# A change to a kernel

A Trainium2 kernel in Tile. Each change is traced through the code before it is run; then its result is given, and at the end why.

## The inputs

From the reference program:

~~~python
D_MODEL = 1024
BATCH = 1
SEQ = 512
DEPTH = 2
N_EVEN = (DEPTH + 1) // 2
N_ODD = DEPTH // 2
GLA_HEADS = 4
GLA_DV = D_MODEL // (2 * GLA_HEADS)
GLA_DK = GLA_DV // 2
GLA_RANK = 16
GLA_GATE_NORM = 16.0
GLA_CHUNK = 16
HGRN_HEADS = 4
HGRN_DV = D_MODEL // (2 * HGRN_HEADS)
HGRN_DK = HGRN_DV // 2
HGRN_CHUNK = 16
HGRN_MIN_F = 1e-20
RET_HEADS = 4
RET_DK = D_MODEL // (2 * RET_HEADS)
RET_DV = (3 * D_MODEL) // (4 * RET_HEADS)
RET_CHUNK = 64
ROPE_BASE = 10000.0
S5_WIDTH = D_MODEL // 4
S5_GROUP_CH = 16
S5_GROUPS = S5_WIDTH // S5_GROUP_CH
S5_STATE = 64
FFN_DIM = ((8 * D_MODEL // 3 + 255) // 256) * 256
CONV_WIDTH = 3
EPS = 1e-6
EVEN_COLS = (GLA_HEADS * GLA_DK, GLA_HEADS * GLA_DK, GLA_HEADS * GLA_DV, GLA_HEADS * GLA_DV, GLA_RANK, GLA_RANK,
             HGRN_HEADS * HGRN_DK, HGRN_HEADS * HGRN_DK, HGRN_HEADS * HGRN_DK, HGRN_HEADS * HGRN_DV, HGRN_HEADS * HGRN_DV)
EVEN_IN = sum(EVEN_COLS)
ODD_IN = sum(ODD_COLS)
F32 = jnp.float32
~~~

The reference program's inputs, by name, type and shape:

~~~text
x: float32 [1, 512, 1024]
mix_norm_g: float32 [2, 1024]
ffn_norm_g: float32 [2, 1024]
final_norm_g: float32 [1024]
w_in_even: float32 [1, 1024, 3360]
w_out_even: float32 [1, 1024, 1024]
gla_wa2: float32 [1, 2, 16, 256]
gla_ba: float32 [1, 2, 256]
gla_norm_g: float32 [1, 512]
hgrn_lb_logits: float32 [2, 1, 256]
hgrn_norm_g: float32 [1, 512]
w_in_odd: float32 [1, 1024, 2816]
w_out_odd: float32 [1, 1024, 1024]
ret_norm_g: float32 [1, 768]
s5_lam_re: float32 [1, 2, 16, 64]
s5_lam_im: float32 [1, 2, 16, 64]
s5_log_dt: float32 [1, 2, 16]
s5_b_re: float32 [1, 16, 64, 16]
s5_b_im: float32 [1, 16, 64, 16]
s5_c_re: float32 [1, 16, 16, 64]
s5_c_im: float32 [1, 16, 16, 64]
s5_d: float32 [1, 256]
s5_glu_w: float32 [1, 256, 256]
s5_glu_b: float32 [1, 256]
ffn_w_up: float32 [2, 1024, 5632]
ffn_conv_w: float32 [2, 3, 5632]
ffn_conv_b: float32 [2, 5632]
ffn_w_down: float32 [2, 2816, 1024]
~~~

## The kernel

This version passes the check below. Parts that the changes do not touch are left out, as marked.

~~~python
# ... lines 1 to 3 stand in the diff
import concourse.bass as bass
import concourse.tile as tile
from concourse import mybir
from concourse.masks import make_identity
F32 = mybir.dt.float32
F32R = mybir.dt.float32r
I32 = mybir.dt.int32
AF = mybir.ActivationFunctionType
ALU = mybir.AluOpType
PSUM = bass.MemoryType.PSUM
S = 512
D = 1024
KD = D // 128
FF = 2816
MF = FF // 128
EPS = 1e-6
S5PAD = 48
W = {
# ... lines 22 to 36 left out
class Sched:
# ... lines 38 to 46 left out
    def chain(self, gen, wait=0.0):
        c = {"gen": gen, "t": self.now + wait, "cond": None, "done": False}
        self.chains.append(c)
        return c
    def prefetch(self):
        n = 0
        for j in self.jobs:
            for i, l in enumerate(j["loads"] if j else ()):
# ... lines 55 to 59 left out
    def step(self):
# ... lines 61 to 76 left out
        try:
            self.block = next(g)
# ... lines 79 to 82 left out
    def advance(self, c):
        try:
            v = next(c["gen"])
# ... lines 86 to 113 left out
class Net:
    def __init__(self, ctx, tc, I, out):
        self.tc, self.nc, self.I, self.out = tc, tc.nc, I, out
        nc = self.nc
        self.sch = Sched(self.chunk, 3)
# ... lines 119 to 121 left out
        self.small = ctx.enter_context(tc.tile_pool(name="small", bufs=1))
        self.small.tile([128, 48], F32, tag="pad1", name="pad1", bufs=1)
        self.dram = ctx.enter_context(
            tc.tile_pool(name="dram", bufs=1, space=bass.MemoryType.DRAM))
        self.ident = self.ctile([128, 128], "ident")
# ... lines 127 to 139 left out
    def stile(self, shape, tag, name, bufs=1):
        return self.small.tile(shape, F32, tag=tag, name=name, bufs=bufs)
# ... lines 142 to 146 left out
    def load_split(self, raw, shape, name):
# ... lines 148 to 152 left out
        eng = nc.vector
# ... lines 154 to 158 left out
    def mm(self, ps, a, b, start=True, stop=True, cost=None):
        self.nc.tensor.matmul(ps, a, b, start=start, stop=stop)
        r = b.dtype == F32R
        one = max(b.free_size() * (0.4167 if r else 0.8333) + 2.5, a.free_size() * 0.8333)
        self.sch.now += cost or one * (1 if r else 2)
# ... lines 164 to 167 left out
    def xmm(self, ps, ch, ks=range(KD)):
        for k in ks:
            self.mm3(ps, (ch[0][:, k, :], ch[1][:, k, :]), (self.xh[k], self.xl[k]),
                     k == 0, k == KD - 1)
            yield
    def norm_start(self, which, name):
        self.nw, self.nn, self.rbc, self.later = which, name, None, []
        self.xh, self.xl = [None] * KD, [None] * KD
        self.acc = self.actp.tile([128, S], F32, tag="nacc", name=f"nacc_{name}", bufs=1)
    def norm_sq(self, k, x):
# ... lines 178 to 180 left out
        else:
            sq = self.actp.tile([128, S], F32, tag="nsq", name=f"nsq_{self.nn}{k}", bufs=2)
            nc.scalar.activation(sq, x, AF.Square)
            eng = nc.vector if k == KD - 1 else nc.gpsimd
# ... lines 185 to 193 left out
        nc.scalar.activation(hi, x, AF.Copy, scale=g)
# ... lines 195 to 215 left out
    def norm_end(self, new_ps, wait=2800.0):
        col = self.colsum_rstd(self.acc, D, new_ps("cs_" + self.nn), self.nn)
        yield wait
        ps = new_ps("bc_" + self.nn)
# ... lines 220 to 222 left out
        self.rcol, self.rbc, self.rps = col, bc, ps
        for fn in self.later:
            fn()
    def scaled(self, fn):
        if self.rbc is None:
            self.later.append(fn)
        else:
            fn()
    def ffn(self, L, env, x, nxt, side=None, tail=None):
        tc, nc = self.tc, self.nc
        with ExitStack() as st:
            fp = st.enter_context(tc.tile_pool(name=f"ffn{L}", bufs=1, reuse_waits="tile"))
            pu = st.enter_context(
                tc.tile_pool(name=f"pu{L}", bufs=1, space=PSUM, reuse_waits="tile"))
            fq = st.enter_context(tc.tile_pool(name=f"ffu{L}", bufs=1, reuse_waits="tile"))
# ... lines 238 to 246 left out
            def up_evac(m, pss):
                cs = []
                for half in range(2):
                    j = m + MF * half
                    u = upad[(2 * m + half) % 4]
                    nc.vector.tensor_tensor(
                        out=u[:, 1 : S + 1], in0=pss[half], in1=self.rbc, op=ALU.mult)
                    c = fq.tile([128, S], F32, tag=f"c{half}", name=f"c{L}_{m}_{half}", bufs=2)
                    cw = self.convp[:, L, j, :]
                    nc.scalar.activation(
                        c, u[:, 1 : S + 1], AF.Identity, scale=cw[:, 1:2], bias=cw[:, 3:4])
                    for tap, o in ((0, 0), (2, 2)):
                        nc.vector.scalar_tensor_tensor(
                            out=c, in0=u[:, o : o + S], scalar=cw[:, tap : tap + 1], in1=c,
                            op0=ALU.mult, op1=ALU.add)
                    cs.append(c)
                sa = fq.tile([128, S], F32, tag="sa", name=f"sa{L}_{m}", bufs=2)
                nc.scalar.activation(sa, cs[0], AF.Silu)
                g = fq.tile([128, S], F32, tag="g", name=f"g{L}_{m}", bufs=2)
                nc.vector.tensor_tensor(out=g, in0=sa, in1=cs[1], op=ALU.mult)
                h = fp.tile([128, S], F32R, tag="gh", name=f"gh{L}_{m}", bufs=9)
                l = fp.tile([128, S], F32R, tag="gl", name=f"gl{L}_{m}", bufs=9)
                nc.scalar.activation(h, g, AF.Copy)
                nc.vector.tensor_tensor(out=l, in0=g, in1=h.bitcast(F32), op=ALU.subtract)
                gh[m], gl[m] = h, l
            def up(m, half, ch):
                ps = new_ps("up", f"pu{L}_{m}_{half}", 4)
                yield from self.xmm(ps, ch)
                pss[m, half] = ps
                if half:
                    pair = [pss.pop((m, h)) for h in range(2)]
                    self.scaled(lambda: up_evac(m, pair))
            def down(r, ks, *chs):
                ms = ROUNDS[r]
                late = len(ms) - (len(ks) > 1)
                pd = [new_ps("dn", f"pd{L}_{r}_{k}", 3) for k in ks]
                for part in (range(late), range(late, len(ms))):
                    for ch, ps in zip(chs, pd):
                        for i in part:
                            self.mm3(ps, (ch[0][:, i, :], ch[1][:, i, :]), (gh[ms[i]], gl[ms[i]]),
                                     i == 0, i == len(ms) - 1)
                            yield
                for k, ps in zip(ks, pd):
                    nc.vector.tensor_tensor(out=x[k], in0=ps, in1=x[k], op=ALU.add)
                    if r == len(ROUNDS) - 1:
                        nxt(k, x[k])
            def last(ks, *chs):
                ms = ROUNDS[-1]
                pd = [new_ps("dn", f"pl{L}_{k}", 3) for k in ks]
                for half in range(2):
                    c = slice(256 * half, 256 * half + 256)
                    for k, ch, ps in zip(ks, chs, pd):
                        for i, m in enumerate(ms):
                            self.mm3(ps[:, c], (ch[0][:, i, :], ch[1][:, i, :]),
                                     (gh[m][:, c], gl[m][:, c]), i == 0, i == len(ms) - 1)
                            yield
                        nc.vector.tensor_tensor(
                            out=x[k][:, c], in0=ps[:, c], in1=x[k][:, c], op=ALU.add)
                        tail(k, half, lambda n: new_ps("up", n, 4))
            pss = {}
            env.update(up=up, down=down, last=last)
            self.sch.chain(self.norm_end(lambda n: new_ps("sm", n, 1), W[f"f{L}_bc"]), W[f"f{L}_cs"])
            if side:
                self.sch.chain(side(lambda shape, n: pu.tile(
                    shape, F32, tag="sm", name=n, bufs=1)), 10000.0)
            self.sch.run()
    def ffn_jobs(self, L):
        env, J = {}, self.sch.job
        def up(m):
            for half in range(2):
                J(lambda ch, m=m, half=half: env["up"](m, half, ch),
                  [(self.I[f"w_up{L}"][m, half], (KD, 128), f"u{L}_{m}_{half}")])
        done = -1
        for r, ms in enumerate(ROUNDS):
            upto = min(ms[-1] + 1, MF - 1)
            for m in range(done + 1, upto + 1):
                up(m)
            done = upto
            groups = [[k] for k in range(KD)]
            if r == len(ROUNDS) - 1:
                groups[0:2] = [[0, 1]]
                if L:
                    groups[-3:] = [[5, 6, 7]]
            for ks in groups:
                J(lambda *chs, r=r, ks=ks: env["down"](r, ks, *chs) if len(ks) < 3 else env["last"](ks, *chs),
                  [(self.I[f"w_down{L}_{r}"][k], (len(ms), 128), f"d{L}_{r}_{k}") for k in ks])
        self.sch.barrier()
        return env
    def even(self):
        tc, nc, I = self.tc, self.nc, self.I
        V, G = nc.vector, nc.gpsimd
# ... lines 338 to 345 stand in the diff
            return pe.tile([128, S], F32, tag="pj", name=name, bufs=2)
        def hd_ps(shape, name):
            return pe.tile(shape, F32, tag="hd", name=name, bufs=3)
# ... lines 349 to 367 stand in the diff
        lb = self.stile([128, 4], "lb", "lb")
        oml = self.stile([128, 4], "oml", "oml")
        V.tensor_tensor(out=lb, in0=lbl, in1=lbl, op=ALU.subtract)
        nc.scalar.activation(lb, lb, AF.Exp)
        V.reciprocal(oml, lb)
        V.tensor_tensor(out=lb, in0=lb, in1=oml, op=ALU.mult)
# ... lines 374 to 384 stand in the diff
            for k in range(KD):
                self.mm3(ps[0:32], (ch[0][:, k, :], ch[1][:, k, :]), (self.xh[k], self.xl[k]),
                         k == 0, k == KD - 1)
# ... lines 388 to 516 stand in the diff
            self.sch.chain(attend(p), W[f"at{p}"])
        def j_v(g, s4, *chs):
            if chs:
                VV[g] = chs
            ps = pj_ps(f"v{g}_{s4}")
            sl = slice(128 * s4, 128 * s4 + 128)
            for k in range(KD):
                c = VV[g][k // 2]
                self.mm3(ps, (self.xh[k][:, sl], self.xl[k][:, sl]),
                         (c[0][:, k % 2, :], c[1][:, k % 2, :]), k == 0, k == KD - 1)
                yield
            v = self.actp.tile([128, S], F32, tag="xres", name=f"v{g}_{s4}", bufs=KD)
            nc.scalar.activation(v, ps, AF.Copy, scale=self.rcol[:, s4 : s4 + 1])
            VV[g, s4] = v
        def attend(p):
# ... lines 532 to 564 stand in the diff
            for e in range(2):
                u = 2 * p + e
# ... lines 567 to 574 stand in the diff
                V.tensor_reduce(out=ss, in_=sq, axis=mybir.AxisListType.X, op=ALU.add)
                col = self.rstd(ss, 128, 4, f"o{u}")
                o = et([128, 4, 128], "o", f"o{u}", 2)
                V.tensor_tensor(
                    out=o, in0=ps, in1=col.unsqueeze(2).to_broadcast([128, 4, 128]), op=ALU.mult)
                rest.append((u, o))
            att.add(p)
            for u, o in rest:
                yield W[f"cs{p}"]
                pt = sm_ps(f"oT{u}")
                for J in range(4):
                    nc.tensor.transpose(pt[:, 128 * J : 128 * J + 128], o[:, J, :], self.ident)
                    self.sch.now += 109
                o = o.rearrange("p a b -> p (a b)")
                if u not in RG:
                    nc.scalar.activation(o, pt, AF.Copy)
                    pt = o
                O[u] = (pt, o)
                finish(u)
        def j_gate(u, ch):
            ps = pj_ps(f"p_g{u}")
            yield from self.xmm(ps, ch)
            r = et([128, S], "r", f"r{u}", 2)
            V.tensor_tensor(out=r, in0=ps, in1=self.rbc, op=ALU.mult)
            nc.scalar.activation(r, r, AF.Silu)
            RG[u] = r
            finish(u)
        def finish(u):
            if u not in O or u not in RG:
                return
            (pt, o), r = O[u], RG[u]
            V.scalar_tensor_tensor(
                out=o, in0=pt, scalar=gn[:, u : u + 1], in1=r, op0=ALU.mult, op1=ALU.mult)
            if u < 4:
                hi = et([128, S], "yh", f"yh{u}", 4, F32R)
                lo = et([128, S], "yl", f"yl{u}", 4, F32R)
            else:
                hi = self.actp.tile([128, S], F32R, tag="xh", name=f"yh{u}", bufs=KD)
                lo = self.actp.tile([128, S], F32R, tag="xl", name=f"yl{u}", bufs=KD)
            nc.scalar.activation(hi, o, AF.Copy)
            V.tensor_tensor(out=lo, in0=o, in1=hi.bitcast(F32), op=ALU.subtract)
            Y[u] = (hi, lo)
            fin.add(u)
# ... lines 618 to 629 stand in the diff
                    for k in ks:
                        yield lambda k=k: k in Y
                        self.mm3(ps, (ch[0][:, k, :], ch[1][:, k, :]), Y[k],
                                 k == order[0], k == order[-1])
            for n, ps in zip(ns, pss):
                V.tensor_tensor(out=x[n], in0=ps, in1=x[n], op=ALU.add)
                if n == 0:
                    self.norm_start(1, "f0")
                self.norm_tile(n, x[n])
        J = self.sch.job
        J(j_lr, [(I["we_lr"], (KD, 32), "lr")])
        def jw(fn, args, src, name, cond=None):
            J(lambda ch: fn(*args, ch), [(src, (KD, 128), name)], cond)
        def jv(g):
            for s4 in range(4):
                J(lambda *c, s4=s4: j_v(g, s4, *c),
                  [(I["we_v"][g, i], (2, S), f"v{g}_{i}") for i in range(4)] if s4 == 0 else [])
# ... lines 647 to 658 stand in the diff
            {"v": jv, "g": jg, "h": jh}[o[0]](int(o[1]))
        for ns in ((0, 1, 2, 3), (4,), (5,), (6,), (7,)):
            J(lambda *c, ns=ns: j_out(ns, 6 if len(ns) > 1 else KD, *c),
              [(I["w_out0"][n], (KD, 128), f"wo0_{n}") for n in ns])
        self.sch.barrier()
        env = self.ffn_jobs(0)
        self.sch.chain(self.norm_end(sm_ps, W["m0_bc"]), W["m0_cs"])
        self.sch.run()
        st.close()
        return x, env
    def s5_params(self, new_ps):
        tc, nc, I = self.tc, self.nc, self.I
        V, G = nc.vector, nc.gpsimd
        sp = self.s5pool
        def T(shape, name, bufs=1, tag=None):
            return sp.tile(shape, F32, tag=tag or name, name=name, bufs=bufs)
        lam = T([128, 3, 16], "s5lam")
        tc.keep_in_program_order(nc.sync.dma_start(out=lam, in_=I["s5_lam"]))
        b = T([128, 2, 16, 16], "s5b", tag="s5zr")
        nc.sync.dma_start(out=b, in_=I["s5_b"])
        c = T([128, 2, 16, 16], "s5c")
        nc.sync.dma_start(out=c, in_=I["s5_c"])
        dsk = T([16, 16], "s5d")
        nc.sync.dma_start(out=dsk, in_=I["s5_d"])
        ec = T([128, 32], "s5e")
        T([128, S5PAD], "s5pad")
        G.memset(ec, float(np.e))
        tmp = T([128, 8, 32], "s5tmp")
        def tt(o, x, y, op, eng=V):
            ins = eng.tensor_tensor(out=o, in0=x, in1=y, op=op)
            if eng is G:
                tc.keep_in_program_order(ins)
        def cmul(o, x, y, t1, t2):
            for _ in spread(o, x, y, t1, t2, V, 0.0):
                pass
        def spread(o, x, y, t1, t2, eng, gap, conj=False):
            tt(t1, x[0], y[0], ALU.mult, eng)
            tt(t2, x[1], y[1], ALU.mult, eng)
            yield gap
            tt(o[0], t1, t2, ALU.add if conj else ALU.subtract, eng)
            tt(t1, x[0], y[1], ALU.mult, eng)
            yield gap
            tt(t2, x[1], y[0], ALU.mult, eng)
            tt(o[1], t1, t2, ALU.subtract if conj else ALU.add, eng)
            yield gap
        lr, li = lam[:, 0, :], lam[:, 1, :]
        tc.keep_in_program_order(
            V.tensor_scalar(out=lr, in0=lr, scalar1=-1e-4, scalar2=None, op0=ALU.min))
        dt = lam[:, 2, :]
        tt(dt, ec[:, 0:16], dt, ALU.pow, G)
        mag = T([128, 1, 16], "s5mag")
        tt(mag[:, 0, :], lr, dt, ALU.mult)
        tt(mag[:, 0, :], ec[:, 0:16], mag[:, 0, :], ALU.pow, G)
        rho8 = self.rho8
        r = T([128, 2, 16], "s5r")
        tc.keep_in_program_order(V.tensor_tensor(out=r[:, 0, :], in0=li, in1=dt, op=ALU.mult))
        V.tensor_scalar(out=r[:, 1, :], in0=r[:, 0, :], scalar1=8.0, scalar2=None, op0=ALU.mult)
        rf = r.rearrange("p a g -> p (a g)")
        t0, t1, t2, t3 = (tmp[:, j, :] for j in range(4))
        sn, cs = tmp[:, 4, :], tmp[:, 5, :]
# ... lines 719 to 723 left out
        V.tensor_scalar(out=t0, in0=rf, scalar1=float(1.0 / two_pi), scalar2=big, op0=ALU.mult, op1=ALU.add)
        V.tensor_scalar(out=t0, in0=t0, scalar1=-big, scalar2=None, op0=ALU.add)
        for cc in (c1, c2, c3):
            V.scalar_tensor_tensor(out=rf, in0=t0, scalar=-cc, in1=rf, op0=ALU.mult, op1=ALU.add)
        V.tensor_scalar(out=rf, in0=rf, scalar1=0.25, scalar2=None, op0=ALU.mult)
        tt(t0, rf, rf, ALU.mult)
        def poly(o, cf):
            V.tensor_scalar(out=o, in0=t0, scalar1=cf[-1], scalar2=cf[-2], op0=ALU.mult, op1=ALU.add)
            for q in cf[-3::-1]:
                tt(o, o, t0, ALU.mult)
                V.tensor_scalar(out=o, in0=o, scalar1=q, scalar2=None, op0=ALU.add)
        yield W["s5l"]
        poly(sn, [(-1.0) ** j / math.factorial(2 * j + 1) for j in range(6)])
        tt(sn, sn, rf, ALU.mult)
        yield W["s5l"]
        poly(cs, [(-1.0) ** j / math.factorial(2 * j) for j in range(7)])
        def norm1(cc, ss, t):
            tt(t, cc, cc, ALU.mult)
            w = tmp[:, 7, 0 : t.shape[-1]]
            tt(w, ss, ss, ALU.mult)
            tt(t, t, w, ALU.add)
            V.tensor_scalar(out=t, in0=t, scalar1=-0.5, scalar2=1.5, op0=ALU.mult, op1=ALU.add)
# ... lines 746 to 759 left out
        for _ in range(2):
# ... lines 761 to 776 left out
        V.tensor_scalar(out=nr, in0=ar, scalar1=-1.0, scalar2=None, op0=ALU.add)
# ... lines 778 to 813 left out
        for d in range(2):
            pp = slice(64 * d, 64 * d + 64)
            V.tensor_copy(bz[pp, :, :, 32 * d : 32 * d + 16], bb[pp])
        V.tensor_scalar(out=c[:, 1], in0=c[:, 1], scalar1=-1.0, scalar2=None, op0=ALU.mult)
# ... lines 818 to 836 left out
        for Q in range(4):
# ... lines 838 to 882 left out
    def odd(self, env):
        tc, nc, I = self.tc, self.nc, self.I
        V, G = nc.vector, nc.gpsimd
        st = ExitStack()
        op = st.enter_context(tc.tile_pool(name="odd", bufs=1, reuse_waits="tile"))
        po = st.enter_context(tc.tile_pool(name="po", bufs=1, space=PSUM, reuse_waits="tile"))
        def ot(shape, tag, name, bufs, dt=F32):
            return op.tile(shape, dt, tag=tag, name=name, bufs=bufs)
        def pj_ps(name):
            return po.tile([128, S], F32, tag="pj", name=name, bufs=2)
# ... lines 893 to 924 left out
        def s5():
# ... lines 926 to 1016 left out
            ch = [t.rearrange("p (i k w) -> p i k w", i=2, k=2) for t in split(raw, "gluw")]
# ... lines 1018 to 1071 left out
        def head(h):
# ... lines 1073 to 1075 left out
            A = []
            for J in range(4):
                sl = slice(128 * J, 128 * J + 128)
                ps = po.tile([128, S], F32, tag="sc", name=f"rs{h}_{J}", bufs=2)
# ... lines 1080 to 1149 left out
                           po.tile([128, S], F32, tag="sc", name=f"wo1_{n}", bufs=2))
# ... lines 1151 to 1169 left out
    def odd_jobs(self):
        env, I, J = {}, self.I, self.sch.job
        def jw(fn, args, src, name, cond=None):
            J(lambda ch: env[fn](*args, ch), [(src, (KD, 128), name)], cond)
# ... lines 1174 to 1197 left out
        for ns in ((0, 1, 2, 3), (4,), (5,), (6,), (7,)):
            J(lambda *c, ns=ns: env["out"](ns, 6 if len(ns) > 1 else KD, *c),
              [(I["w_out1"][n], (KD, 128), f"wo1_{n}") for n in ns])
        self.sch.barrier()
# ... lines 1202 to 1213 left out
    def start(self, acc2, sq2, warm):
        nc = self.nc
        for _ in range(10):
# ... lines 1217 to 1230 left out
        for k, x in enumerate(xs):
            if k % 2 == 0:
                self.norm_sq(k, x)
            else:
                t = acc2 if k == 1 else sq2
                nc.vector.tensor_tensor(out=t, in0=x, in1=x, op=ALU.mult)
                if k > 1:
                    nc.vector.tensor_tensor(out=acc2, in0=acc2, in1=sq2, op=ALU.add)
        nc.vector.tensor_tensor(out=self.acc, in0=self.acc, in1=acc2, op=ALU.add)
        return first, second
    def run(self):
# ... lines 1242 to 1250 left out
        with tc.tile_pool(name="s5p", bufs=1, reuse_waits="tile") as sp:
# ... lines 1252 to 1254 left out
        V, G = nc.vector, nc.gpsimd
        gain = lambda k: self.gains[:, 4, k : k + 1]
        def after1(k, xk):
# ... lines 1258 to 1261 left out
            nc.scalar.activation(xk, xk, AF.Copy, scale=gain(k))
        def tail(k, half, new_ps):
            c = slice(256 * half, 256 * half + 256)
            xk = x[k][:, c]
            sq = self.actp.tile([128, 256], F32, tag="nsq", name=f"nsq_fin{k}{half}", bufs=2)
            nc.scalar.activation(sq, xk, AF.Square)
            if k < KD - 1:
                V.tensor_tensor(out=self.acc[:, c], in0=self.acc[:, c], in1=sq, op=ALU.add)
                nc.scalar.activation(xk, xk, AF.Copy, scale=gain(k))
            else:
                self.sch.chain(finish(half, sq, new_ps), W["fin_cs"] * (1 - half))
        def finish(half, sq, new_ps):
            c = slice(256 * half, 256 * half + 256)
            ps = new_ps(f"cs_fin{half}")
            one = self.ones[:, 0:1]
            for i in range(2):
                p = slice(128 * i, 128 * i + 128)
                self.mm(ps[:, i : i + 1], self.acc[:, c][:, p], one, True, False)
                self.mm(ps[:, i : i + 1], sq[:, p], one, False, True)
            col = self.rstd(ps, D, 2, f"fin{half}")
            yield W["fin_bc"] * (1 - half)
            bc = new_ps(f"bc_fin{half}")
            self.rows(col, bc)
            bc = bc[:, 0:256]
            rb = self.actp.tile([128, 256], F32, tag="rstd", name=f"rstd_fin{half}", bufs=1)
            nc.scalar.activation(rb, bc, AF.Copy)
            V.scalar_tensor_tensor(
                out=x[7][:, c], in0=x[7][:, c], scalar=gain(7), in1=bc, op0=ALU.mult, op1=ALU.mult)
            for k in (4, 5, 6):
                G.tensor_tensor(out=x[k][:, c], in0=x[k][:, c], in1=rb, op=ALU.mult)
            for k in (0, 1, 2, 3):
                V.tensor_tensor(out=x[k][:, c], in0=x[k][:, c], in1=bc, op=ALU.mult)
            for i, k in enumerate((7, 0, 4, 1, 5, 2, 6, 3)):
                q = nc.scalar if half and i % 2 else nc.sync
# ... lines 1296 to 1298 left out
def layout(inp):
    f = np.ascontiguousarray
    a = {}
    col = lambda v: np.asarray(v).reshape(KD, 128).T
    a["gains"] = f(np.stack(
        [col(inp["mix_norm_g"][0]), col(inp["ffn_norm_g"][0]), col(inp["mix_norm_g"][1]),
         col(inp["ffn_norm_g"][1]), col(inp["final_norm_g"])], axis=1))
    cw = np.asarray(inp["ffn_conv_w"])
    cb = np.asarray(inp["ffn_conv_b"])
    cp = np.concatenate([cw, cb[:, None, :]], axis=1)
    a["convp"] = f(cp.reshape(2, 4, 44, 128).transpose(3, 0, 2, 1))
    a["xT"] = f(np.asarray(inp["x"])[0].T.reshape(KD, 128, S).transpose(1, 0, 2))
    for L in range(2):
        w = np.asarray(inp["ffn_w_up"][L]).reshape(KD, 128, 2, MF, 128)
        a[f"w_up{L}"] = f(w.transpose(3, 2, 1, 0, 4).reshape(MF, 2, 128, KD * 128))
        w = np.asarray(inp["ffn_w_down"][L]).reshape(MF, 128, 8, 128)
        for r, ms in enumerate(ROUNDS):
            a[f"w_down{L}_{r}"] = f(
                w[ms[0] : ms[-1] + 1].transpose(2, 1, 0, 3).reshape(8, 128, len(ms) * 128))
    w = np.asarray(inp["w_in_even"][0])
    cuts = np.cumsum([256, 256, 512, 512, 16, 16, 256, 256, 256, 512, 512])[:-1]
# ... lines 1320 to 1331 stand in the diff
    a["we_g"] = f(np.stack(
# ... lines 1333 to 1348 stand in the diff
    blk = lambda m, i: ntile(m[:, 128 * i : 128 * i + 128])
    a["wo_qk"] = f(np.stack([np.stack([blk(rq, h), blk(rk, h)]) for h in range(4)]))
    perm = np.arange(256).reshape(2, 8, 16).transpose(0, 2, 1).reshape(256)
    su = su[:, perm]
    a["wo_su"] = f(np.stack([blk(su, i) for i in range(2)]))
    a["wo_g"] = f(np.stack([blk(rg, i) for i in range(6)]))
    a["wo_v"] = f(rv.reshape(4, 2, 128, 2, 384).transpose(3, 0, 2, 1, 4).reshape(2, 4, 128, 768))
    wo = np.asarray(inp["w_out_odd"][0])
    wo = np.concatenate([wo[:768], wo[768:][perm]], axis=0)
    a["w_out1"] = f(np.stack([blk(wo, n) for n in range(KD)]))
    a["ret_gn"] = f(np.asarray(inp["ret_norm_g"][0]).reshape(6, 128).T)
    g = np.asarray(inp["s5_glu_w"][0])[perm][:, perm].reshape(2, 128, 2, 128)
    a["s5_glu_w"] = f(g.transpose(2, 1, 0, 3).reshape(2, 128, 256))
    a["s5_glu_b"] = f(np.asarray(inp["s5_glu_b"][0])[perm].reshape(2, 128).T)
    lam = [np.asarray(inp[n][0]).transpose(0, 2, 1).reshape(128, 16) for n in ("s5_lam_re", "s5_lam_im")]
    ldt = np.broadcast_to(np.asarray(inp["s5_log_dt"][0])[:, None, :], (2, 64, 16)).reshape(128, 16)
    a["s5_lam"] = f(np.stack(lam + [ldt], axis=1))
    dup = lambda m: np.concatenate([m, m], axis=0)
    a["s5_b"] = f(dup(np.stack(
        [np.asarray(inp[n][0]).transpose(1, 0, 2) for n in ("s5_b_re", "s5_b_im")], axis=1)))
    a["s5_c"] = f(dup(np.stack(
        [np.asarray(inp[n][0]).transpose(2, 0, 1) for n in ("s5_c_re", "s5_c_im")], axis=1)))
    a["s5_d"] = f(np.asarray(inp["s5_d"][0]).reshape(16, 16).T)
    a.update(tables())
    return a
def tables():
    t = {}
    inv = np.float32(10000.0) ** (-np.arange(64, dtype=np.float32) / np.float32(64))
    ang = np.arange(S, dtype=np.float32)[:, None] * inv[None, :].astype(np.float32)
    cos, sin = np.cos(ang).T, np.sin(ang).T
    t["rope"] = np.ascontiguousarray(np.stack(
        [np.concatenate([cos, cos]), np.concatenate([sin, -sin])], axis=1).astype(np.float32))
    d = np.arange(896)[None, :] - 384 - np.arange(128)[:, None]
    out = []
    for h in range(4):
        lf, lb = np.log1p(-(2.0 ** (-5.0 - h))), np.log1p(-(2.0 ** (-5.5 - h)))
        m = np.where(d >= 0, np.exp(lf * np.maximum(d, 0)), 0.0)
        m = m + np.where(d <= 0, np.exp(lb * np.maximum(-d, 0)), 0.0)
# ... lines 1387 to 1389 left out
def kernel(**inputs):
    import concourse.bacc as bacc
    from concourse.bass_utils import run_bass_kernel_spmd
# ... lines 1393 to 1404 left out
    return np.ascontiguousarray(got.transpose(1, 0, 2).reshape(D, S).T[None])
~~~

## The check

Each version is built for the chip and then run in the instruction-level simulator with its race detector on. The run must end, and the outputs must be finite and agree with the reference within bounds. A version can fail by a data race, a semaphore race, a deadlock, NaN or inf, wrong values, a read of memory that it has not written, or a refusal by the build. The simulator fills memory that was never written with NaN and refuses most reads of bytes that still belong to an earlier tile. Tile gives a tile its slot at its first write; tiles of one tag take their slots in the order in which the code first writes them, while other ready work may be reordered; a deadlock over slots is found when the kernel is built.

## Change 1, to the kernel above

~~~diff
--- before.py
+++ after.py
@@ -1,3 +1,4 @@
+import itertools
 import math
 from contextlib import ExitStack
 import numpy as np
@@ -338,8 +339,9 @@
         st = ExitStack()
         ep = st.enter_context(tc.tile_pool(name="even", bufs=1, reuse_waits="tile"))
         pe = st.enter_context(tc.tile_pool(name="pe", bufs=1, space=PSUM, reuse_waits="tile"))
-        LV = [1, 2, 4, 8, 16]
+        LV = [1, 2, 4, 8, 16, 32]
         S2 = 2 * S
+        KW, AW = S2 + 128, S2 + 8
         def et(shape, tag, name, bufs, dt=F32):
             return ep.tile(shape, dt, tag=tag, name=name, bufs=bufs)
         def pj_ps(name):
@@ -349,19 +351,16 @@
         def sm_ps(name):
             return pe.tile([128, S], F32, tag="sm", name=name, bufs=1)
         em = st.enter_context(tc.tile_pool(name="evenm", bufs=1, reuse_waits="tile"))
-        masks = em.tile([128, 5, 32], I32, tag="masks", name="masks", bufs=1)
+        masks = em.tile([128, 6, 64], I32, tag="masks", name="masks", bufs=1)
         ba = self.stile([128, 4], "ba", "ba")
         gn = self.stile([128, 8], "gn", "gn")
         wa = et([32, 4, 128], "wa", "wa", 1)
         G.memset(wa, 0.0)
         lbl = self.stile([128, 4], "lbl", "lbl")
-        qz = [et([128, S2], f"qz{i}", f"qz{i}", 1) for i in range(5)]
-        for i, t in enumerate(qz):
-            (V if i % 2 else G).memset(t, 0.0)
         first = self.start(et([128, S], "o", "acc2", 2), et([128, S], "o", "sq2", 2), sm_ps("warm"))
         for d in range(2):
             nc.sync.dma_start(
-                out=wa[16 * d : 16 * d + 16, :, 64 * d : 64 * d + 64], in_=I["gla_wa2"][d])
+                out=wa[16 * d : 16 * d + 16, d::2, :], in_=I["gla_wa2"][d])
         for t, n in ((ba, "gla_ba"), (lbl, "hgrn_lb"), (masks, "masks"), (gn, "even_gn"),
                      (self.convp, "convp")):
             nc.sync.dma_start(out=t, in_=I[n])
@@ -374,11 +373,12 @@
         V.tensor_tensor(out=lb, in0=lb, in1=lb, op=ALU.subtract)
         V.tensor_scalar(out=oml, in0=lb, scalar1=-1.0, scalar2=1.0, op0=ALU.mult, op1=ALU.add)
         P, AS, VV, O, RG, Y = {}, {}, {}, {}, {}, {}
+        two, turn = pe.tile([128, 2, S], F32, tag="sc", name="sc", bufs=1), itertools.count()
         lr = et([32, S], "r", "lr", 2)
         att, emitted, fin = set(), set(), set()
         def pair(p):
             if p not in P:
-                P[p] = [et([128, 2, S], n, f"{n}{p}", 2) for n in "qka"]
+                P[p] = [et([128, w], n, f"{n}{p}", 2) for n, w in (("q", S2), ("k", KW), ("a", AW))]
             return P[p]
         def j_lr(ch):
             ps = hd_ps([128, S], "p_lr")
@@ -388,129 +388,134 @@
                 yield
             self.scaled(lambda: V.tensor_tensor(
                 out=lr, in0=ps[0:32], in1=self.rbc[0:32], op=ALU.mult))
-        def j_qk(u, ch):
-            ps = pj_ps(f"p_qk{u}") if u < 2 else hd_ps([128, S], f"p_qk{u}")
+        def dirs(x):
+            return x[:, 0:S2].rearrange("p (d s) -> p d s", d=2)
+        def j_q(p, ch):
+            ps = pj_ps(f"p_q{p}")
             yield from self.xmm(ps, ch)
-            self.scaled(lambda: self.sch.chain(prep_gla(u, ps)))
-        def prep_gla(u, ps):
-            p, e = divmod(u, 2)
-            q, k, a = pair(p)
-            rbc = self.rbc
-            V.tensor_tensor(out=q[0:64, e], in0=ps[0:64], in1=rbc[0:64], op=ALU.mult)
-            V.scalar_tensor_tensor(
-                out=k[0:64, e], in0=ps[64:128], scalar=0.125, in1=rbc[64:128],
-                op0=ALU.mult, op1=ALU.mult)
-            V.tensor_tensor(out=q[64:128, e], in0=ps[0:64], in1=rbc[0:64], op=ALU.mult)
-            V.scalar_tensor_tensor(
-                out=k[64:128, e], in0=ps[64:128], scalar=0.125, in1=rbc[64:128],
-                op0=ALU.mult, op1=ALU.mult)
-            pz = hd_ps([128, S], f"z{u}")
-            self.mm(pz, wa[:, u, :], lr)
-            b = ba[:, u : u + 1]
-            t = et([128, S], "e", f"e{u}", 2)
-            nc.scalar.activation(t, pz, AF.Abs, bias=b)
-            V.tensor_scalar(
-                out=a[:, e], in0=pz, scalar1=b, scalar2=0.0, op0=ALU.add, op1=ALU.min)
-            nc.scalar.activation(t, t, AF.Exp, scale=-1.0)
-            nc.scalar.activation(t, t, AF.Ln, bias=1.0)
-            V.tensor_tensor(out=a[:, e], in0=a[:, e], in1=t, op=ALU.subtract)
-            if e:
-                nc.scalar.activation(a, a, AF.Exp, scale=1.0 / 16.0)
-                self.sch.chain(scores(p), W[f"sc{p}"])
+            q = dirs(pair(p)[0])
+            def evac():
+                V.tensor_tensor(out=q[:, 0], in0=ps, in1=self.rbc, op=ALU.mult)
+                nc.scalar.activation(q[:, 1], q[:, 0], AF.Copy)
+            self.scaled(evac)
+        def j_k(p, ch):
+            ps = pj_ps(f"p_k{p}") if p == 0 else hd_ps([128, S], f"p_k{p}")
+            yield from self.xmm(ps, ch)
+            k = dirs(pair(p)[1])
+            def evac():
+                V.scalar_tensor_tensor(
+                    out=k[:, 0], in0=ps, scalar=0.125, in1=self.rbc, op0=ALU.mult, op1=ALU.mult)
+                nc.scalar.activation(k[:, 1], k[:, 0], AF.Copy)
+                self.sch.chain(gates(p))
+            self.scaled(evac)
+        def gates(p):
+            af = pair(p)[2]
+            a = dirs(af)
+            for d in range(2):
+                i = 2 * p + d
+                pz = hd_ps([128, S], f"z{i}")
+                self.mm(pz, wa[:, i, :], lr)
+                b = ba[:, i : i + 1]
+                t = et([128, S], "e", f"e{i}", 2)
+                nc.scalar.activation(t, pz, AF.Abs, bias=b)
+                V.tensor_scalar(
+                    out=a[:, d], in0=pz, scalar1=b, scalar2=0.0, op0=ALU.add, op1=ALU.min)
+                nc.scalar.activation(t, t, AF.Exp, scale=-1.0)
+                nc.scalar.activation(t, t, AF.Ln, bias=1.0)
+                V.tensor_tensor(out=a[:, d], in0=a[:, d], in1=t, op=ALU.subtract)
+            nc.scalar.activation(af[:, 0:S2], af[:, 0:S2], AF.Exp, scale=1.0 / 16.0)
+            self.sch.chain(scores(p), W[f"sc{p}"])
             return
             yield
         def j_hq(p, ch):
             ps = pj_ps(f"p_hq{p}")
             yield from self.xmm(ps, ch)
-            q, k, a = pair(p)
+            q = dirs(pair(p)[0])
             tmp = et([128, S], "e", f"hq{p}", 2)
             V.tensor_tensor(out=tmp, in0=ps, in1=self.rbc, op=ALU.mult)
-            for e in range(2):
-                for o in (0, 64):
-                    nc.scalar.activation(q[o : o + 64, e], tmp[64 * e : 64 * e + 64], AF.Silu)
-        def j_hz(p, e, ch):
-            hh = 2 * (p - 2) + e
-            ps = pj_ps(f"p_hz{hh}")
+            for d in range(2):
+                nc.scalar.activation(q[:, d], tmp, AF.Silu)
+        def j_hz(p, d, ch):
+            i = 2 * (p - 2) + d
+            ps = pj_ps(f"p_hz{i}")
             yield from self.xmm(ps, ch)
-            q, k, a = pair(p)
-            z = et([128, S], "e", f"hz{hh}", 2)
+            q, k, a = (dirs(x) for x in pair(p))
+            z = et([128, S], "e", f"hz{i}", 2)
             V.tensor_tensor(out=z, in0=ps, in1=self.rbc, op=ALU.mult)
-            nc.scalar.activation(a[:, e], z, AF.Sigmoid)
-            nc.scalar.activation(k[:, e], z, AF.Sigmoid, scale=-1.0)
-            om = oml[:, hh : hh + 1]
-            V.tensor_scalar(out=a[:, e], in0=a[:, e], scalar1=om, scalar2=lb[:, hh : hh + 1],
+            nc.scalar.activation(a[:, d], z, AF.Sigmoid)
+            nc.scalar.activation(k[:, d], z, AF.Sigmoid, scale=-1.0)
+            om = oml[:, i : i + 1]
+            V.tensor_scalar(out=a[:, d], in0=a[:, d], scalar1=om, scalar2=lb[:, i : i + 1],
                             op0=ALU.mult, op1=ALU.add)
-            V.tensor_scalar(out=k[:, e], in0=k[:, e], scalar1=om, scalar2=None, op0=ALU.mult)
-            V.tensor_scalar(out=a[:, e], in0=a[:, e], scalar1=1e-20, scalar2=None, op0=ALU.max)
-            if e:
+            V.tensor_scalar(out=k[:, d], in0=k[:, d], scalar1=om, scalar2=None, op0=ALU.mult)
+            V.tensor_scalar(out=a[:, d], in0=a[:, d], scalar1=1e-20, scalar2=None, op0=ALU.max)
+            if d:
                 self.sch.chain(scores(p), W[f"sc{p}"])
+        def left_right(x, nb, h):
+            x = x[:, 0 : (2 * nb + 2) * h].rearrange("p (d m h) -> p d m h", d=2, h=h)
+            return x[:, :, 0:nb:2, :]
+        def right_left(x, nb, h):
+            x = x[:, h : (2 * nb - 1) * h].rearrange("p (d m h) -> p d m h", d=2, h=h)
+            return x[:, :, 0:nb-1:2, :]
         def scores(p):
             yield (lambda: p < 2 or p - 2 in att), 0.0
-            q, k, a = (x.rearrange("p u s -> p (u s)") for x in P[p])
-            t = et([128, S], f"t{p % 2}", f"t{p}", 1)
-            s = et([128, 8, 32], f"s{p % 2}", f"s{p}", 1)
-            A = et([128, 8, 128], "A", f"A{p}", 2)
-            def small(rhs, i):
-                ps = pe.tile([128, 8, 32], F32, tag="sc", name=f"sc{p}_{i}", bufs=2)
-                for J in range(8):
-                    for b in range(4):
-                        c = slice(128 * J + 32 * b, 128 * J + 32 * b + 32)
-                        self.mm(ps[32 * b : 32 * b + 32, J, :], k[:, c], rhs[:, c], cost=34)
+            q, k, a = P[p]
+            t = et([128, S + 8], f"t{p % 2}", f"t{p}", 1)
+            s = et([128, 2, 256], f"s{p % 2}", f"s{p}", 1)
+            s4 = s.rearrange("p e (J c) -> p e J c", c=64)
+            A = et([128, 2, 4, 128], "A", f"A{p}", 2)
+            def products(h):
+                half = 256 * (next(turn) % 2)
+                ps = two[:, :, half : half + 256].rearrange("p e (J c) -> p e J c", c=64)
+                for J in range(4):
+                    for d in range(2):
+                        for b in range(2):
+                            for e in range(2):
+                                r = slice(64 * e, 64 * e + 64)
+                                o = S * d + 128 * J + 64 * b
+                                out = ps[64 * b : 64 * b + 64, e, J, :]
+                                st, w = k[r, o : o + 64], q[r, o : o + 64]
+                                if h == 64:
+                                    if b == d:
+                                        o += 64 - 128 * d
+                                        self.mm(out, st, q[r, o : o + 64], cost=60)
+                                elif h == 0:
+                                    self.mm(out, st, w, d == 0, d == 1, cost=50)
+                                else:
+                                    half = lambda v: v.rearrange(
+                                        "p (n two h) -> p n two h", two=2, h=h)[:, :, 1 - d, :]
+                                    self.mm(half(out), st, half(w), cost=25)
                 return ps
-            psd = small(q, "d")
-            V.tensor_tensor(out=q, in0=q, in1=a, op=ALU.mult)
+            psd = products(0)
+            V.tensor_tensor(out=q, in0=q, in1=a[:, 0:S2], op=ALU.mult)
             T, h = a, 1
             while h <= 64:
-                n = S2 // (2 * h)
-                q3 = q.rearrange("p (n two h) -> p n two h", two=2, h=h)
-                k3 = k.rearrange("p (n two h) -> p n two h", two=2, h=h)
-                if h <= 16:
+                nb = S // h
+                n = nb // 2
+                if h == 1:
+                    nc.scalar.activation(s, psd.rearrange("p e J c -> p e (J c)"), AF.Copy)
+                yield W[f"lv{p}_0"] if h == 1 else W[f"lv{p}"]
+                ps = products(h)
+                for x, half, tt in (
+                        (right_left(q, nb, h), right_left, left_right(T, nb, 1)),
+                        (left_right(k, nb, h), left_right, right_left(T, nb, 1))):
+                    V.tensor_tensor(
+                        out=x, in0=x, in1=tt.to_broadcast([128, 2, n, h]), op=ALU.mult)
+                nT = (t if h in (1, 4, 16) else a) if h < 64 else self.stile([128, 8], "t128", f"t128_{p}", 2)
+                t2 = T[:, 0 : 4 * n].rearrange("p (n two) -> p n two", two=2)
+                V.tensor_tensor(out=nT[:, 0 : 2 * n], in0=t2[:, :, 0], in1=t2[:, :, 1], op=ALU.mult)
+                l, r = slice(0, 64), slice(64, 128)
+                if h <= 32:
                     i = LV.index(h)
-                    if p:
-                        yield (lambda: (p - 1, h) in emitted), 0.0
-                    z3 = qz[i].rearrange("p (n two h) -> p n two h", two=2, h=h)
-                    nc.scalar.activation(z3[0:64, :, 1, :], q3[0:64, :, 1, :], AF.Copy)
-                    nc.scalar.activation(z3[64:128, :, 0, :], q3[64:128, :, 0, :], AF.Copy)
-                if h == 1:
-                    V.tensor_copy(s, psd)
-                yield W[f"lv{p}_0"] if h == 1 else W[f"lv{p}"]
-                if h <= 16:
-                    ps = small(qz[i], i)
+                    V.copy_predicated(
+                        out=s4, mask=masks[:, i : i + 1, :].unsqueeze(1).to_broadcast([128, 2, 4, 64]),
+                        data=ps)
                 else:
-                    ps = pe.tile([128, 8, h], F32, tag="sc", name=f"L{p}_{h}", bufs=2)
-                    for J in range(8):
-                        for b in range(0, 128, 2 * h):
-                            l = slice(128 * J + b, 128 * J + b + h)
-                            r = slice(128 * J + b + h, 128 * J + b + 2 * h)
-                            self.mm(ps[b : b + h, J, :], k[0:64, l], q[0:64, r], cost=h * 1.2)
-                            self.mm(ps[b + h : b + 2 * h, J, :], k[64:128, r], q[64:128, l],
-                                    cost=h * 1.2)
-                emitted.add((p, h))
-                t2 = T.rearrange("p (n two) -> p n two", two=2)
-                tl, tr = t2[:, :, 0:1], t2[:, :, 1:2]
-                def upd(eng, x3, p0, half, tt):
-                    pp = slice(p0, p0 + 64)
-                    eng.tensor_tensor(
-                        out=x3[pp, :, half, :], in0=x3[pp, :, half, :],
-                        in1=tt[pp].to_broadcast([64, n, h]), op=ALU.mult)
-                upd(V, q3, 0, 1, tl)
-                upd(V, q3, 64, 0, tr)
-                upd(G, k3, 64, 1, tl)
-                upd(V, k3, 0, 0, tr)
-                nT = (t if h in (1, 4, 16) else a)[:, 0:n] if h < 64 else self.stile([128, 8], "t128", f"t128_{p}", 2)
-                V.tensor_tensor(out=nT, in0=t2[:, :, 0], in1=t2[:, :, 1], op=ALU.mult)
-                if h <= 16:
-                    V.copy_predicated(
-                        out=s, mask=masks[:, i : i + 1, :].to_broadcast([128, 8, 32]), data=ps)
-                else:
-                    for b in range(0, 128, 2 * h):
-                        l, r = slice(b, b + h), slice(b + h, b + 2 * h)
-                        nc.scalar.activation(A[l, :, r], ps[l], AF.Copy)
-                        nc.scalar.activation(A[r, :, l], ps[r], AF.Copy)
-                if h == 16:
-                    for b in range(0, 128, 32):
-                        c = slice(b, b + 32)
-                        V.tensor_copy(A[c, :, c], s[c])
+                    nc.scalar.activation(A[l, :, :, r], ps[l], AF.Copy)
+                    nc.scalar.activation(A[r, :, :, l], ps[r], AF.Copy)
+                if h == 32:
+                    nc.scalar.activation(A[l, :, :, l], s4[l], AF.Copy)
+                    nc.scalar.activation(A[r, :, :, r], s4[r], AF.Copy)
                 T = nT
                 h *= 2
             AS[p] = (A, T)
@@ -532,33 +537,34 @@
             g = p // 2
             yield (lambda: (g, 3) in VV), 0.0
             A, T = AS[p]
-            f, b = slice(0, 64), slice(64, 128)
-            Q = [P[p][0][:, e] for e in range(2)]
+            Q, K = (dirs(x) for x in P[p][0:2])
             hv = [slice(128 * (u % 4), 128 * (u % 4) + 128) for u in (2 * p, 2 * p + 1)]
+            heads = [slice(64 * e, 64 * e + 64) for e in range(2)]
+            steps = ((0, 1, 2), (3, 2, 1))
             kTs, Sis = [], []
-            for e in range(2):
-                k = P[p][1][:, e]
-                pk = hd_ps([128, 4, 128], f"kT{p}{e}")
-                for J in range(4):
-                    nc.tensor.transpose(pk[:, J, :], k[:, 128 * J : 128 * J + 128], self.ident)
+            for d in range(2):
+                pk = hd_ps([128, 4, 128], f"kT{p}{d}")
+                for J in steps[d]:
+                    nc.tensor.transpose(pk[:, J, :], K[:, d, 128 * J : 128 * J + 128], self.ident)
                     self.sch.now += 107
-                kT = et([128, 4, 128], "kT", f"kT{p}{e}", 2)
-                nc.scalar.activation(kT, pk, AF.Copy)
+                kT = et([128, 4, 128], "kT", f"kT{p}{d}", 2)
+                c = slice(d, d + 3)
+                nc.scalar.activation(kT[:, c], pk[:, c], AF.Copy)
                 kTs.append(kT)
             yield W[f"dS{p}"]
-            for e in range(2):
-                dS = hd_ps([128, 4, 128], f"dS{p}{e}")
-                for J in range(4):
-                    self.mm(dS[:, J, :], kTs[e][:, J, :], VV[g, J][:, hv[e]])
-                Si = et([128, 4, 128], "Si", f"Si{p}{e}", 2)
-                G.memset(Si[f, 0, :], 0.0)
-                G.memset(Si[b, 3, :], 0.0)
-                V.tensor_copy(Si[f, 1, :], dS[f, 0, :])
-                V.tensor_copy(Si[b, 2, :], dS[b, 3, :])
-                for pp, o, i, c in ((f, 2, 1, 1), (b, 1, 2, 2), (f, 3, 2, 2), (b, 0, 1, 1)):
+            for d in range(2):
+                dS = hd_ps([128, 4, 128], f"dS{p}{d}")
+                for J in steps[d]:
+                    for e in range(2):
+                        self.mm(dS[heads[e], J, :], kTs[d][:, J, heads[e]], VV[g, J][:, hv[e]])
+                Si = et([128, 4, 128], "Si", f"Si{p}{d}", 2)
+                up = 1 - 2 * d
+                c = steps[d][0]
+                V.tensor_copy(Si[:, c + up, :], dS[:, c, :])
+                for c in steps[d][1:]:
                     V.scalar_tensor_tensor(
-                        out=Si[pp, o, :], in0=Si[pp, i, :], scalar=T[pp, 4 * e + c : 4 * e + c + 1],
-                        in1=dS[pp, c, :], op0=ALU.mult, op1=ALU.add)
+                        out=Si[:, c + up, :], in0=Si[:, c, :], scalar=T[:, 4 * d + c : 4 * d + c + 1],
+                        in1=dS[:, c, :], op0=ALU.mult, op1=ALU.add)
                 Sis.append(Si)
             yield (lambda: p == 0 or (2 * p - 1 in fin and 2 * p - 2 in fin)), W[f"o{p}"]
             rest = []
@@ -567,8 +573,10 @@
                 ps = hd_ps([128, 4, 128], f"o{u}")
                 for J in range(4):
                     c = slice(128 * J, 128 * J + 128)
-                    self.mm(ps[:, J, :], A[:, 4 * e + J, :], VV[g, J][:, hv[e]], True, False)
-                    self.mm(ps[:, J, :], Q[e][:, c], Sis[e][:, J, :], False, True)
+                    self.mm(ps[:, J, :], A[:, e, J, :], VV[g, J][:, hv[e]], True, False)
+                    ds = [d for d in range(2) if J != 3 * d]
+                    for d in ds:
+                        self.mm(ps[:, J, :], Q[heads[e], d, c], Sis[d][heads[e], J, :], False, d == ds[-1])
                 sq = self.actp.tile([128, 4, 128], F32, tag="nsq", name=f"osq{u}", bufs=2)
                 nc.scalar.activation(sq, ps, AF.Square)
                 ss = self.stile([128, 4], "ss", f"ss{u}", 2)
@@ -618,12 +626,14 @@
         x = [None] * KD
         def j_out(ns, early, *chs):
             pss = []
+            if len(ns) > 2:
+                sc = pe.tile([128, 2, S], F32, tag="sc", name="wo0_sc", bufs=1)
             for i, n in enumerate(ns):
                 xt = self.actp.tile([128, S], F32, tag="xres", name=f"x0_{n}", bufs=KD)
                 nc.sync.dma_start(out=xt, in_=I["xT"][:, n, :])
                 x[n] = xt
                 pss.append(pj_ps(f"wo0_{n}") if i < 2 else
-                           pe.tile([128, S], F32, tag="sc", name=f"wo0_{n}", bufs=2))
+                           sc[:, i - 2])
             order = [4, 5, 6, 7, 0, 1, 2, 3] if n == KD - 1 else list(range(KD))
             for ks in (order[:early], order[early:]):
                 for ps, ch in zip(pss, chs):
@@ -647,12 +657,12 @@
         def jh(p):
             o = 4 + 3 * (p - 2)
             jw(j_hq, (p,), I["we_qk"][o], f"hq{p}", lambda: p - 2 in att)
-            for e in range(2):
-                jw(j_hz, (p, e), I["we_qk"][o + 1 + e], f"hz{p}{e}")
+            for d in range(2):
+                jw(j_hz, (p, d), I["we_qk"][o + 1 + d], f"hz{p}{d}")
         def jg(u):
             jw(j_gate, (u,), I["we_g"][u], f"g{u}", lambda: u < 2 or u - 2 in fin)
-        for u in range(4):
-            jw(j_qk, (u,), I["we_qk"][u], f"qk{u}")
+        for i in range(4):
+            jw(j_k if i % 2 else j_q, (i // 2,), I["we_qk"][i], f"qk{i}")
         for i, ch in enumerate(first):
             self.sch.jobs[i]["got"].append(ch)
         for o in "v0 g0 g1 v1 h2 g2 g3 h3 g4 g5 g6 g7".split():
@@ -1320,12 +1330,10 @@
     gq, gk, gv, gr, gf, gb, hq, zf, zb, hi, hg = np.split(w, cuts, axis=1)
     def ntile(c):
         return c.reshape(KD, 128, c.shape[1]).transpose(1, 0, 2).reshape(128, -1)
-    hd = lambda m, h: m[:, 64 * h : 64 * h + 64]
-    pair = lambda m, n, h: np.concatenate([hd(m, h), hd(n, h)], axis=1)
+    pair = lambda m, p: m[:, 128 * p : 128 * p + 128]
     a["we_lr"] = f(ntile(np.concatenate([gf, gb], axis=1)))
-    qk = [pair(gq, gk, h) for h in range(4)]
-    for p in (0, 2):
-        qk += [hq[:, 64 * p : 64 * p + 128], pair(zf, zb, p), pair(zf, zb, p + 1)]
+    qk = [pair(m, p) for p in range(2) for m in (gq, gk)]
+    qk += [pair(m, p) for p in range(2) for m in (hq, zf, zb)]
     a["we_qk"] = f(np.stack([ntile(c) for c in qk]))
     vv = lambda m: m.reshape(4, 2, 128, S).transpose(0, 2, 1, 3).reshape(4, 128, 2 * S)
     a["we_v"] = f(np.stack([vv(gv), vv(hi)]))
@@ -1333,16 +1341,16 @@
         [ntile(m[:, 128 * h : 128 * h + 128]) for m in (gr, hg) for h in range(4)]))
     a["w_out0"] = f(np.stack(
         [ntile(np.asarray(inp["w_out_even"][0])[:, 128 * n : 128 * n + 128]) for n in range(KD)]))
-    a["gla_wa2"] = f(np.asarray(inp["gla_wa2"][0]).reshape(2, 16, 4, 64))
-    fb = lambda v: f(np.asarray(v).reshape(2, 4, 64).transpose(0, 2, 1).reshape(128, 4))
+    a["gla_wa2"] = f(np.asarray(inp["gla_wa2"][0]).reshape(2, 16, 2, 128))
+    fb = lambda v: f(np.asarray(v).reshape(2, 2, 128).transpose(2, 1, 0).reshape(128, 4))
     a["gla_ba"] = fb(inp["gla_ba"][0])
     a["hgrn_lb"] = fb(np.asarray(inp["hgrn_lb_logits"])[:, 0])
     a["even_gn"] = f(np.concatenate(
         [np.asarray(inp["gla_norm_g"][0]), np.asarray(inp["hgrn_norm_g"][0])]).reshape(8, 128).T)
-    j = np.arange(128)[:, None] % 32
-    i = np.arange(32)[None, :]
+    j = np.arange(128)[:, None] % 64
+    i = np.arange(64)[None, :]
     a["masks"] = f(np.stack(
-        [((j // (2 * h)) == (i // (2 * h))) & ((j // h) != (i // h)) for h in (1, 2, 4, 8, 16)],
+        [((j // (2 * h)) == (i // (2 * h))) & ((j // h) != (i // h)) for h in (1, 2, 4, 8, 16, 32)],
         axis=1).astype(np.int32))
     w = np.asarray(inp["w_in_odd"][0])
     rq, rk, rv, rg, su = np.split(w, np.cumsum([512, 512, 768, 768, 256])[:-1], axis=1)
~~~

### Trace

1. The diff in order:
- `import itertools`; `LV` gains 32; `KW` = 1152 and `AW` = 1032.
- `masks` becomes [128, 6, 64]; the five `qz` tiles go; the `wa` DMA targets `wa[16 * d : 16 * d + 16, d::2, :]`.
- `two` is one PSUM tile of [128, 2, 512], tag `sc`, bufs=1. The `q`, `k`, `a` tiles become flat and padded.
- `j_qk`/`prep_gla` become `j_q`, `j_k`, `gates`; `j_hq` and `j_hz` work by direction.
- `scores` is rewritten around `products`, `left_right`, `right_left`.
- `attend` is rewritten by direction, without the `Si` memsets.
- `j_out` takes its third and fourth accumulators from `wo0_sc`.
- Job lists and `layout` are repacked.

2. PSUM space. Are there still eight banks? `pj` 2, `hd` 3 and `sm` 1 make six. `sc` was two one-bank tiles and is now one tile of 2*512*4 = 4096 bytes, two banks. Total eight. In SBUF, `qz` frees 20 KiB; growth is 1 KiB for `k`, 64 bytes each for `a` and the `t` pair, 2 KiB for `s`, and 896 bytes for `masks`. Space shrinks.

3. Layout against loads. `gla_wa2` reshaped (2,16,2,128) gives [16,2,128] per d, matching `wa[.., d::2, :]`, so i = 2*pair + d. `fb` gives (128, pair, d), also column 2p+d, as `gates` and `j_hz` index. `we_qk` is gq0, gk0, gq1, gk1, then hq, zf, zb per pair; `o = 4 + 3 * (p - 2)` gives 4 and 7. Masks are 6 by 64. `G.memset(wa, 0.0)` still precedes the DMAs. Consistent.

4. Halves by hand. `left_right` at h=1, nb=512 views 1026 columns with d stride 513. For d=0 it picks blocks 0,2,..,510; for d=1 it starts at 513, that is position 1 of the second half, up to 1023. `right_left` views columns 1..1022 with d stride 511: d=0 gives 1,3,..,511 and d=1 starts at 512, position 0. At h=64, nb=8: the `k` view ends at 18*64 = 1152 = `KW`, with four blocks each; on `T` it ends at 18. At h=2, T is `t`, view 514 of 520. Does any picked element fall in padding? The last d=1 block is nb+1+nb-2 = 2nb-1, inside S2. Padding is never read.

5. Decay rule. Forward q takes its right half times the left total; k takes its left half times the right total; backward mirrors it. The pairs `right_left(q)` with `left_right(T)`, and `left_right(k)` with `right_left(T)`, give exactly that, as the old `upd` calls did. T goes a, t, a, t, a, t, a, then `t128`: at h=32 it reads `t` and writes `a`, at h=64 it reads `a`. nT gets 2n entries: 512, ..., 8. No level writes the tile it reads.

6. `products(0)` accumulates with `d == 0, d == 1`. Can a `first_mm` between the two halves clear the bits? The Trainium skill's PSUM page says that a start clears the whole bank on the quadrants written. Output (b, e) sits in bank e, quadrants 2b and 2b+1. Order within J is d=0 over four (b, e), then d=1 over four. Between the d=0 and d=1 matmuls of one (b, e) there are only other (b, e), in another bank or quadrants. The next J starts after d=1. Another pair's start cannot enter, since no yield lies inside and matmuls into one bank of one tensor keep queue order. Closed.

7. Row tiles. `k[r]` with r = 64e selects a row tile; two row tiles of one tiling mode writing one bank and quadrant at once collide. Here row tile e always writes `two[:, e]`, its own 2 KiB bank. The b index only changes the column tile, on disjoint partitions.

8. Turns. `half` is rebound to a lambda in the loop; does that corrupt `ps`? `ps` is already built. `psd` is copied into `s` before the first yield, and each later `ps` is consumed before the next yield, so two chains sharing `two` cannot overwrite live data out of program order; WAR and bank overlap on the one tensor are tracked.

9. Coverage. For h of 1 to 32, d=0 writes the right columns and d=1 the left columns of each 64, all of them; `copy_predicated` reads only written data. At h=64 the two matmuls are b=d=0 (q at o+64) and b=d=1 (q at o-64); the largest o is 960, reading 896..959. Both partition halves get 64 columns. `A` receives ll, rr at h=32 and lr, rl at h=64, complete. For h of 1 to 32 the unmasked products are finite since decays are at most 1. Patterns have at most three free dimensions.

10. `attend`. d=0 transposes J=0,1,2 and copies `kT[:, 0:3]`; d=1 uses 3,2,1 and copies 1:4. `dS` reads exactly those. `Si` for d=0: slot 1 = dS0; 2 = Si1*T[1]+dS1; 3 = Si2*T[2]+dS2. For d=1: slot 2 = dS3; 1 = Si2*T[6]+dS2; 0 = Si1*T[5]+dS1. Is the dropped memset missed? Unwritten slots are 0 for d=0 and 3 for d=1; `J != 3 * d` skips J=0 and J=3. Closed. Output u: A with start, then one or two K=64 matmuls at partitions 64e on both operands, stop on `ds[-1]`. Row tile e writes its own `o{u}` tile.

11. Slots. `pj` holds `p_q0`, `p_k0`, then `p_q1` as a third tile, while `p_q0` is read only by a deferred `evac`. Could this lock? `evac` needs `self.rbc` from `norm_end`, whose matmuls go to other tags and do not depend on `p_q1`; under `tc.manual_schedule` PE keeps its written order, so `Sched` has to emit them ahead of it. `hd` has `p_lr`, `z0`, `z1`; `p_k1` waits for `p_lr`, read by the `lr` evacuation listed first in `later`. No cycle if `Sched` emits `norm_end` in time.

12. `wo0_sc` has one slot, behind `two`. Its first write comes after k=0..5 are in `Y`, thus after attend(2). If some scores(3) matmuls were emitted later, would a cycle form? They depend on P[3], `two`, and attend(1) having been emitted, none on `wo0_sc`, but with PE's order fixed by `tc.manual_schedule` they would stand behind its first write: a cycle, unless they are emitted before it. The exact timing lies in `W` and `Sched`, left out.

13. Weighing. The riskiest new accesses are the `first_mm` pair in `products(0)` and the dropped `Si` zeros; the loop order J, d, b, e and `J != 3 * d` close them. The remaining doubt is `sc` and `pj` slot timing through unseen scheduler lines. The forecast is that the version passes.

Verdict before the run: it passes the check (chance of passing: 83 in 100).

### Result

The version passed the check.

## Why change 1 passed

A near version failed with a data race:

~~~text
PsumBankConflict: PSUM bank conflict (core 0): PE WRITE(sc_d0_430) and the earlier PE WRITE(sc_d0_430) both use PSUM bank 6, partitions 0-31, and nothing orders them: the earlier instruction is PE instruction #123 and engine PE is only synchronized with PE instructions through #90. PSUM collision: two Tensor Engine matmuls from different row tiles (stationary operands at SBUF partitions 0 and 64, tiling mode 64x64) write the same PSUM bank quadrant (partitions 0-63 and 0-63) without ordering. The PE array runs different row tiles of one tiling mode concurrently; on trn2 this is NRT error 1004 (PSUM_COLLISION) at 4 or more fp32 columns per matmul and silently wrong sums at 1-2 columns.
[cut]
~~~

From that version to this one (the hunks that bear on the fault; 7 others are left out):

~~~diff
--- before.py
+++ after.py
@@ -373,4 +374,5 @@
         V.tensor_scalar(out=oml, in0=lb, scalar1=-1.0, scalar2=1.0, op0=ALU.mult, op1=ALU.add)
         P, AS, VV, O, RG, Y = {}, {}, {}, {}, {}, {}
+        two, turn = pe.tile([128, 2, S], F32, tag="sc", name="sc", bufs=1), itertools.count()
         lr = et([32, S], "r", "lr", 2)
         att, emitted, fin = set(), set(), set()
@@ -460,8 +462,10 @@
             q, k, a = P[p]
             t = et([128, S + 8], f"t{p % 2}", f"t{p}", 1)
-            s = et([128, 8, 64], f"s{p % 2}", f"s{p}", 1)
-            A = et([128, 8, 128], "A", f"A{p}", 2)
-            def products(name, h):
-                ps = pe.tile([128, 8, 64], F32, tag="sc", name=name, bufs=2)
+            s = et([128, 2, 256], f"s{p % 2}", f"s{p}", 1)
+            s4 = s.rearrange("p e (J c) -> p e J c", c=64)
+            A = et([128, 2, 4, 128], "A", f"A{p}", 2)
+            def products(h):
+                half = 256 * (next(turn) % 2)
+                ps = two[:, :, half : half + 256].rearrange("p e (J c) -> p e J c", c=64)
                 for J in range(4):
                     for d in range(2):
@@ -470,5 +474,5 @@
                                 r = slice(64 * e, 64 * e + 64)
                                 o = S * d + 128 * J + 64 * b
-                                out = ps[64 * b : 64 * b + 64, 4 * e + J, :]
+                                out = ps[64 * b : 64 * b + 64, e, J, :]
                                 st, w = k[r, o : o + 64], q[r, o : o + 64]
                                 if h == 64:
~~~

The riskiest place is `products`. Its stationary slices `k[r, o : o + 64]`, with `r = slice(64 * e, 64 * e + 64)`, put e=0 and e=1 in different row tiles that the PE array runs concurrently.

The deciding rule is in the message, and the Trainium skill's page on PSUM agrees: TensorE writes from different row tiles of one tiling mode must not meet unordered in one bank and quadrant.

The near version made `ps` one [128, 8, 64] F32 tile, 8*64*4 = 2048 bytes, exactly one bank, and wrote `ps[64 * b : 64 * b + 64, 4 * e + J, :]`. Both values of e thus wrote the same partitions of one bank, back to back, since e is the innermost loop. The message shows this: tile `sc_d0_430`, bank 6, stationary operands at partitions 0 and 64. It does not name J or d; the operands at 0 and 64 are e=0 and e=1, and the outputs on partitions 0-63 are those of b=0.

Here `two` is [128, 2, S], 2048 bytes per e, and `out = ps[64 * b : 64 * b + 64, e, J, :]` gives each row tile its own bank. `turn` only alternates halves inside those banks.

The kernel before the change also used rows 0:64 and 64:128 at h of 32 and 64, but wrote `ps[b : b + h, J, :]` and `ps[b + h : b + 2 * h, J, :]`, disjoint quadrants.

The trace in hindsight. The forecast was right. Step 7 decided it: row tile e always writes `two[:, e]`, while b changes only the column tile. Step 6 adds that the `d == 0, d == 1` accumulation is not cleared in between, and step 10 that the dropped zeros of `Si` are never read.

One false step was found, without effect on the verdict: step 1 says that `q`, `k` and `a` become padded, but `q` has the width `S2`, and only `k` (`KW`) and `a` (`AW`) are padded.

Steps 11 and 12 rest on left-out lines of `Sched` and the `W` timings; the pass settles for this build that the `pj`, `hd` and `sc` slots do not deadlock. No run of this version on a chip is shown.

To carry over. When a matmul is split into stationary slices at different start partitions, check for each pair of row tiles whether their outputs fall in the same PSUM bank and quadrant, by counting the bytes that the row index moves the output.
